# A change to a kernel

A Trainium2 kernel in raw Bass. Each change is traced through the code before it is run; then its result is given, and at the end why.

## The inputs

From the reference program:

~~~python
D_MODEL = 1024
BATCH = 1
SEQ = 256
DEPTH = 2
N_A = DEPTH // 2
N_B = DEPTH - N_A
CONV_W = 3
D_FF = 2816
N_HEADS = 16
N_KV_GROUPS = 4
HPG = N_HEADS // N_KV_GROUPS
HEAD_DIM = 64
CMP_LEN = 32
CMP_STRIDE = 16
CMP_HIDDEN = 128
SLC_LEN = 64
N_SEL = 16
WINDOW = 512
Q_BLOCK = 128
BAND = WINDOW + Q_BLOCK
N_BUCKETS = 32
MAX_DISTANCE = 128
N_KV_SLOTS = 6
EPS = 1e-6
NEG = -1e30
kernel_name = 'yoco_shortconv_nsa_hybrid'
_drawn_inputs = setup_inputs
def setup_inputs(seed: int = 0) -> dict:
    key = jax.random.key(seed)
    k = jax.random.split(key, 20)
    def nrm(kk, shape, scale):
        return jax.random.normal(kk, shape, jnp.float32) * scale
    def gain(kk, shape):
        return 1.0 + 0.02 * jax.random.normal(kk, shape, jnp.float32)
    d, f, hd = D_MODEL, D_FF, N_HEADS * HEAD_DIM
    return {
        'x': nrm(k[0], (BATCH, SEQ, d), 1.0),
        'mix_norm': gain(k[1], (DEPTH, d)),
        'a_w_in': nrm(k[2], (N_A, d, 3 * d), d ** -0.5),
        'a_conv': nrm(k[3], (N_A, CONV_W, d), CONV_W ** -0.5),
        'a_w_out': nrm(k[4], (N_A, d, d), d ** -0.5),
        'ffn_norm': gain(k[5], (DEPTH, d)),
        'ffn_up': nrm(k[6], (DEPTH, d, 2 * f), d ** -0.5),
        'ffn_conv': nrm(k[7], (DEPTH, CONV_W, 2 * f), CONV_W ** -0.5),
        'ffn_down': nrm(k[8], (DEPTH, f, d), f ** -0.5),
        'kv_norm': gain(k[9], (d,)),
        'w_kv': nrm(k[10], (d, N_KV_SLOTS * N_KV_GROUPS * HEAD_DIM), d ** -0.5),
        'cmp_pe': nrm(k[11], (2, CMP_LEN, HEAD_DIM), 0.1),
        'cmp_w1': nrm(k[12], (2, CMP_LEN * HEAD_DIM, CMP_HIDDEN), (CMP_LEN * HEAD_DIM) ** -0.5),
        'cmp_b1': nrm(k[13], (2, CMP_HIDDEN), 0.02),
        'cmp_w2': nrm(k[14], (2, CMP_HIDDEN, HEAD_DIM), CMP_HIDDEN ** -0.5),
        'b_w_qg': nrm(k[15], (N_B, d, hd + 3 * N_HEADS), d ** -0.5),
        'b_w_o': nrm(k[16], (N_B, hd, d), hd ** -0.5),
        'rel_bias': nrm(k[17], (N_BUCKETS, N_HEADS), 0.5),
        'final_norm': gain(k[18], (d,)),
    }
def setup_inputs(seed=0):
    import zlib
    import numpy as np
    out = dict(_drawn_inputs(seed))
    spreads = {}
    factors = {'ffn_norm': 3.358, 'kv_norm': 8.0, 'cmp_pe': 11.04, 'cmp_b1': 47.85, 'final_norm': 8.418}
    for name, (base, spread) in spreads.items():
        noise = np.random.default_rng([zlib.crc32(name.encode()), seed]).standard_normal(out[name].shape)
        drawn = base * np.exp(spread * noise) if base else spread * noise
        out[name] = jnp.asarray(drawn.astype(out[name].dtype))
    for name, factor in factors.items():
        out[name] = (out[name] * factor).astype(out[name].dtype)
    return out
~~~

## The kernel

This version passes the check below. Parts that the changes do not touch are left out, as marked.

~~~python
import math
from contextlib import ExitStack
import numpy as np
import concourse.bass as bass
from concourse import mybir
ALU = mybir.AluOpType
ACT = mybir.ActivationFunctionType
F32 = mybir.dt.float32
F32R = mybir.dt.float32r
P = 128
D = 1024
T = 256
KT = D // P
F = 2816
FU = F // P
AU = D // P
HEADS = 16
GROUPS = 4
HPG = HEADS // GROUPS
HD = 64
CL, CS = 32, 16
NC = (T - CL) // CS + 1
BUCKETS = 32
MAXD = 128
EPS = 1e-6
NEG = -1e30
PW = 1024
PAR = {}
_at = 0
for _name, _n in (("gains", 6 * KT), ("a_taps", 3 * AU), ("f_taps", 2 * 2 * FU * 3), ("pe", 2 * 16),
                  ("b1", 2), ("w2", 2 * HD)):
    PAR[_name] = _at
    _at += _n
NPAR = _at
GAIN = {"mix0": 0, "ffn0": 1, "kv": 2, "mix1": 3, "ffn1": 4, "final": 5}
B_ORDER = ([("cmp", t) for t in range(4)] + [("key", t) for t in range(4)] + [("val", t) for t in range(4)]
           + [("w1", 0), ("gate", 0), ("w1", 1), ("q", 0), ("w1", 2), ("q", 1), ("w1", 3)] + [("q", t) for t in range(2, 8)]
           + [("o", t) for t in range(8)])
NB = len(B_ORDER)
UP_SLOTS, DOWN_SLOTS = 6, 3
AHEAD = 6
O_FIRST = B_ORDER.index(("o", 0))
Q_BEFORE = 5
Q_ROUND = {1: 5, 4: 6, 7: 7}
def q_index(t):
    return B_ORDER.index(("q", t))
NC0 = (P - CL) // CS + 1
def plan_pieces():
    order = [("a", "up", u, c) for u in range(AU) for c in range(3)]
    order += [("f0", "up", u, c) for u in range(FU) for c in range(2)]
    order += [("b", "up", b, 0) for b in range(NB)]
    order += [("f1", "up", u, c) for u in range(FU) for c in range(2)]
    downs = [("a", "down", u, 0) for u in range(AU)] + [("f0", "down", u, 0) for u in range(FU)]
    downs += [("f1", "down", u, 0) for u in range(FU)]
    table = {}
    for keys in (order, downs):
        used, turns = {}, {}
        for n, key in enumerate(keys):
            st, kind, u, c = key
            if kind == "up":
                slot = {"a": 3 * (u % 2) + c, "b": (u + 2) % 6}.get(st, 2 * (u % 3) + c)
            else:
                slot = UP_SLOTS + (u % 2 if st == "a" else u % 3)
            turns[slot] = turns.get(slot, 0) + 1
            table[key] = dict(n=n, slot=slot, turn=turns[slot], prev=used.get(slot))
            used[slot] = n
    return table
def bucket_of(dist):
    half = BUCKETS // 2
    if dist < half:
        return dist
    large = half + int(np.float32(np.log(np.float32(dist) / np.float32(half))) / np.float32(math.log(MAXD / half))
                       * np.float32(BUCKETS - half))
    return min(large, BUCKETS - 1)
def one_hot_of_distances():
    hot = np.zeros((BUCKETS + 1, 512), np.float32)
    for m in range(511):
        hot[bucket_of(255 - m) if m <= 255 else BUCKETS, m] = 1.0
    return hot
def build(nc, xT, par, hot, rel, a_up, a_down, f_up, f_down, b_up, b_down, scratch, out):
    piece = plan_pieces()
    ctx = ExitStack()
    with ctx:
        def sb(name, shape, dt=F32):
            return ctx.enter_context(nc.sbuf_tensor(name, shape, dt))
        def sem(name):
            return ctx.enter_context(nc.semaphore(name))
# ... lines 88 to 91 left out
        gq_lo = sb("gq_lo", [P, KT, T], F32R)
        w_hi = sb("w_hi", [P, UP_SLOTS + DOWN_SLOTS, PW], F32R)
        w_lo = sb("w_lo", [P, UP_SLOTS + DOWN_SLOTS, PW], F32R)
        staged = sb("staged", [P, UP_SLOTS + 1, PW])
        bias = sb("bias", [P, HEADS, T])
        y = sb("y", [P, 2, 16 * 4 * NC], F32R)
# ... lines 98 to 103 left out
        eps = sb("eps", [P, 1])
        small = sb("small", [P, 320])
        work = sb("work", [P, 8560])
        def part(at, n, rows=P):
            return work[0:rows, at:at + n]
# ... lines 109 to 120 left out
        NS = 800
# ... lines 122 to 134 left out
        tiny = sb("tiny", [P, 1])
        bank = [ctx.enter_context(nc.psum_tensor(f"bank{i}", [P, 512], F32)) for i in range(8)]
# ... lines 137 to 140 left out
        hi_down, lo_down, used_down = sem("hi_down"), sem("lo_down"), sem("used_down")
# ... lines 142 to 163 left out
        NORM = {"a": 0, "f0": 1, "b": 2, "f1": 3, "end": 4}
        GAIN_OF = {"a": "mix0", "f0": "ffn0", "b": "kv", "f1": "ffn1"}
        LAST_PIECE = {"f0": (used_down, piece[("a", "down", AU - 1, 0)]["n"]), "b": (used_down, piece[("f0", "down", FU - 1, 0)]["n"]),
                      "f1": (used_up, piece[("b", "up", NB - 1, 0)]["n"]), "end": (used_down, piece[("f1", "down", FU - 1, 0)]["n"])}
        RSTD_AT = {"a": 2, "f0": 3, "b": 5, "f1": 6, "end": 7}
        def looped(i):
            return not isinstance(i, int)
        ROUNDS = 6
        def gain(name, kt):
            at = PAR["gains"] + GAIN[name] * KT + kt
            return params[:, at:at + 1]
        def tap(st, c, i, k, ring, which):
            if st == "a":
                at = PAR["a_taps"] + 3 * k + which + 3 * ring * i
            else:
                at = PAR["f_taps"] + 3 * ((int(st[1]) * 2 + c) * FU + k) + which + 3 * ring * i
            return params[:, bass.ds(at, 1)]
        def piece_of(st, kind, k, c):
            return piece[(st, kind, k, c)]
        def before(q, st, kind):
            if st[0] == "f" and kind == "down":
                return max(-1 if q["prev"] is None else q["prev"], q["n"] - DOWN_SLOTS)
            return q["prev"]
        def stride(st, kind):
            return {"a": {"up": 6, "down": 2}}.get(st, {"up": 6, "down": 3})[kind]
        blocks = [y[:], gx[:, :, 0:16 * 4 * NC]]
        hidden = [bank[6], bank[3]]
        def pair_bank(b):
            return bank[b // 2 % 3][:, b % 2 * T:(b % 2 + 1) * T]
        def q_bank(t):
            return bank[{0: 1, 1: 0, 2: 2}.get(t, 7)][:, 0:T]
        block = ctx.enter_context(nc.Block())
        @block.sync
        def _(sp):
            def load(st, kind, k, c, i=0):
                q = piece_of(st, kind, k, c)
                move = stride(st, kind) * i
                ring = 2 if st == "a" else 3
                s = min(q["slot"], UP_SLOTS)
                if kind == "up":
                    if q["prev"] is not None:
                        sp.wait_ge(lo_up, q["prev"] + 1 + move)
                elif q["n"] > 0:
                    sp.wait_ge(lo_down, q["n"] + move)
                unit = k + ring * i
                if st == "a":
                    src = a_up[unit, c] if kind == "up" else a_down[unit]
                elif st == "b":
                    src = b_up[k] if k < O_FIRST else b_down[k - O_FIRST]
                else:
                    src = f_up[int(st[1]), unit, c] if kind == "up" else f_down[int(st[1]), unit]
                n = 8 * 3 * HEADS if st == "b" and B_ORDER[k][0] == "gate" else PW
                sp.dma_start(staged[:, s, 0:n], src[:, 0:n]).then_inc(landed[s], 16)
            def ups(st, k, i=0):
                for c in range(3 if st == "a" else 2):
                    load(st, "up", k, c, i)
            ups("a", 0)
            ups("a", 1)
            load("a", "down", 0, 0)
            with sp.Fori(0, AU // 2 - 1) as i:
                for k in (2, 3):
                    ups("a", k, i)
                    load("a", "down", k - 1, 0, i)
            load("a", "down", AU - 1, 0)
            for st in ("f0", "f1"):
                ups(st, 0)
                load(st, "down", 0, 0)
                ups(st, 1)
                ups(st, 2)
                with sp.Fori(0, ROUNDS) as i:
                    for k in (3, 4, 5):
                        ups(st, k, i)
                        load(st, "down", k - 2, 0, i)
                ups(st, FU - 1)
                for k in range(FU - 3, FU):
                    load(st, "down", k, 0)
                if st == "f0":
                    for b in range(NB):
                        load("b", "up", b, 0)
            for b in range(4):
                sp.wait_ge(out_done, 2 * b + 2)
                sp.dma_start(out[:, 2 * b:2 * b + 2, :], x[:, 2 * b:2 * b + 2, :]).then_inc(stored, 16)
            sp.wait_ge(stored, 64)
        @block.gpsimd
        def _(pool):
            nc.gpsimd.memset(ones[:], 1.0).then_inc(consts_done, 1)
            nc.gpsimd.memset(ident[:], 0.0).then_inc(consts_done, 1)
            nc.gpsimd.memset(eps[:], EPS).then_inc(consts_done, 1)
            nc.gpsimd.memset(rowmask[:], 1.0).then_inc(consts_done, 1)
            pool.wait_ge(consts_done, 4)
            nc.gpsimd.affine_select(out=ident[:], in_=ident[:], compare_op=ALU.not_equal, fill=1.0, base=0,
                                    pattern=[[-1, P]], channel_multiplier=1).then_inc(consts_done, 1)
            nc.gpsimd.affine_select(out=rowmask[:], in_=rowmask[:], compare_op=ALU.is_ge, fill=0.0, base=P - CL,
                                    pattern=[[0, 1]], channel_multiplier=-1).then_inc(consts_done, 1)
            def norm(st):
                k = NORM[st]
                for b in range(1, 3):
                    pool.wait_ge(squared, 4 * k + b + 1)
                    if b > 1:
                        pool.wait_ge(summed, 2 * k + 1)
                    total = sumsq[:].rearrange("p h t -> p (h t)")
                    nc.gpsimd.tensor_tensor(total, total, squares[:, b % 2, :], ALU.add).then_inc(summed, 1)
            def pads(n):
                nc.gpsimd.memset(shifted[:, :, :, 0:2], 0.0).then_inc(padded, 1)
            pads(0)
            norm("a")
            pool.wait_ge(rows_copied, 1)
            pool.dma_start(scratch, rows_sb).then_inc(rows_stored, 16)
            pool.wait_ge(rows_stored, 16)
            diagonals = bass.AP(tensor=scratch.tensor, offset=0, ap=[[1, P], [384, HEADS], [1, T]])
            pool.dma_start(bias[:], diagonals).then_inc(bias_landed, 16)
            norm("f0")
            norm("b")
            for j in range(2):
                pool.wait_ge(tokens_shifted, j + 1)
                if j:
                    pool.wait_ge(block_lo_done, 1)
                tok, pe_j = tokens[:, j, 0, 0:1], params[:, PAR["pe"] + 16 * j:PAR["pe"] + 16 * j + 16]
                tok = bass.AP(tensor=tok.tensor, offset=tok.offset, ap=[tok.ap[0], [2, 16], [T, GROUPS], [CS, NC]])
                pe_j = pe_j.unsqueeze(2).unsqueeze(3).to_broadcast([P, 16, GROUPS, NC])
                nc.gpsimd.tensor_tensor(block_in.rearrange("p (i g c) -> p i g c", i=16, g=GROUPS), tok, pe_j,
                                        ALU.add).then_inc(block_done, 1)
                pool.wait_ge(block_hi_done, j + 1)
                nc.gpsimd.tensor_tensor(blocks[j][:, 1, :], block_in, blocks[j][:, 0, :].bitcast(F32),
                                        ALU.subtract).then_inc(block_lo_done, 1)
            pool.wait_ge(block_lo_done, 2)
            nc.gpsimd.memset(soft[:, :, NC0:NC], 0.0).then_inc(zeroed, 1)
            for e in range(HEADS):
                pool.wait_ge(weighted, e + 1)
                for n in NARROW:
                    at, w = SPANS[n]
                    q = nc.gpsimd.tensor_scalar(soft[:, e % 3, at:at + w], soft[:, e % 3, at:at + w],
                                                stats[:, e % 3, 18 + n:19 + n], None, ALU.mult)
                q.then_inc(normed, 1)
            pool.wait_ge(headed, HEADS)
            pads(1)
            norm("f1")
            norm("end")
        @block.scalar
        def _(act):
# ... lines 304 to 306 left out
            for b in range(4):
                act.dma_start(x[:, 2 * b:2 * b + 2, :], xT[:, 2 * b:2 * b + 2, :]).then_inc(x_landed[b], 16)
            def lead(st, kind, k, c, i=0):
                q = piece_of(st, kind, k, c)
                move = stride(st, kind) * i
                s = min(q["slot"], UP_SLOTS)
                hi, used = (hi_up, used_up) if kind == "up" else (hi_down, used_down)
                if kind == "up":
                    act.wait_ge(landed[s], 16 * q["turn"] + 16 * i)
                else:
                    act.wait_ge(landed[s], 16 * (q["n"] + 1) + 16 * move)
                last = before(q, st, kind)
                if last is not None and last >= 0:
                    act.wait_ge(used, last + 1 + move)
                n = 8 * 3 * HEADS if st == "b" and B_ORDER[k][0] == "gate" else PW
                nc.scalar.activation(w_hi[:, q["slot"], 0:n], staged[:, s, 0:n], ACT.Copy).then_inc(hi, 1)
            def norm(st, first=False, meanwhile=()):
                k = NORM[st]
                for b in range(4):
                    if first:
                        act.wait_ge(x_landed[b], 16)
                    else:
                        act.wait_ge(x_new, 4 * (k - 1) + b + 1)
                    if first and b == 0:
                        act.wait_ge(par_landed, 16)
                    if st != "end":
                        for kt in (2 * b, 2 * b + 1):
                            nc.scalar.activation(gx_hi[:, kt, :], x[:, kt, :], ACT.Copy,
                                                 scale=gain(GAIN_OF[st], kt)).then_inc(gx_hi_done, 1)
                    if b == 3:
                        act.wait_ge(summed, 2 * k + 1)
                    dst = sumsq[:].rearrange("p h t -> p (h t)") if b == 0 else squares[:, b % 2, :]
                    nc.scalar.activation(dst, x[:, 2 * b:2 * b + 2, :].rearrange("p k t -> p (k t)"),
                                         ACT.Square).then_inc(squared, 1)
                nc.scalar.activation(tiny[:, 0:1], eps[:], ACT.Sqrt)
                for q in meanwhile:
                    lead(*q)
                act.wait_ge(norm_summed, k + 1)
                q = nc.scalar.activation(deviation, bank[3][:, 0:T], ACT.Sqrt, bias=eps[:], scale=1.0 / D)
                if st == "b":
                    q = nc.scalar.activation(rstd_t[:, 2:4], bank[3][:, T:T + 2], ACT.Sqrt, bias=eps[:], scale=1.0 / D)
                q.then_inc(deviated, 1)
            def step(st, k, ahead, i=0):
                ring = 2 if st == "a" else 3
                r = k % ring
                u = k + ring * i
                early, middle, late = ahead
                for q in early:
                    lead(*q)
                for c in range(1 if st == "a" else 2):
                    if c == 0:
                        act.wait_ge(scaled[st], u + 1)
                    nc.scalar.activation(conv[:, r, c, :], shifted[:, r, c, 2:2 + T], ACT.Copy,
                                         scale=tap(st, c, i, k, ring, 2)).then_inc(tapped[st], 1)
                for q in middle:
                    lead(*q)
                if st != "a":
                    act.wait_ge(convolved[st], 4 * u + 3)
                    nc.scalar.activation(conv[:, r, 0, :], conv[:, r, 0, :], ACT.Silu).then_inc(silued[st], 1)
                act.wait_ge(y_done[st], u + 1)
                q = piece_of(st, "down", k, 0)
                back = {"a": 2, "f0": 3, "f1": 3}[st]
                if k >= back or looped(i):
                    act.wait_ge(used_down, q["n"] - back + 1 + stride(st, "down") * i)
                nc.scalar.activation(y_hi[:, r * T:(r + 1) * T], conv[:, r, 1, :], ACT.Copy).then_inc(y_hi_done[st], 1)
                for q in late:
                    lead(*q)
            def stage(st, nxt):
                if st == "a":
                    step(st, 0, AHEAD_A(0))
                    step(st, 1, AHEAD_A(1))
                    with act.Fori(0, 2) as i:
                        for k in (2, 3):
                            step(st, k, AHEAD_A(k, i), i)
                else:
                    step(st, 0, ([(st, "down", 1, 0)], [], []))
                    with act.Fori(0, ROUNDS) as i:
                        for k in (1, 2, 3):
                            step(st, k, AHEAD_F(st, k, i), i)
                    step(st, 19, AHEAD_F(st, 19))
                units = AU if st == "a" else FU
                step(st, units - 2, (nxt[0][0:1], nxt[0][1:2], [(st, "down", units - 1, 0)]))
                step(st, units - 1, ([], [], nxt[1]))
            lead("a", "up", 0, 0)
            norm("a", first=True, meanwhile=START_A)
            stage("a", [UPS("f0", 0), UPS("f0", 1)])
            norm("f0", meanwhile=UPS("f0", 2))
            lead("f0", "down", 0, 0)
            stage("f0", [B_PIECES(0, 2), B_PIECES(2, 4)])
            norm("b", meanwhile=B_PIECES(4, 6))
            for kt in range(KT):
                nc.scalar.activation(gq_hi[:, kt, :], x[:, kt, :], ACT.Copy, scale=gain("mix1", kt)).then_inc(gq_hi_done, 1)
            UB = piece[("b", "up", 0, 0)]["n"]
            for b, (what, t) in enumerate(B_ORDER):
                if b in (2, 4):
                    j = b // 2 - 1
                    act.wait_ge(b_evacuated, 2 * j + 2)
                    nc.scalar.activation(tokens[HD:P, j, :, 0:T - 1], tokens[0:HD, j, :, 1:T], ACT.Copy).then_inc(tokens_shifted, 1)
                if b in (6, 12):
                    j = 0 if b == 6 else 1
                    act.wait_ge(block_done, j + 1)
# ... lines 408 to 418 left out
                if (what, t) == ("q", 2):
                    act.wait_ge(gelu_step, 3)
                    nc.scalar.activation(gelu[:, 3, :], gelu[:, 2, :], ACT.Tanh, scale=math.sqrt(2 / math.pi)).then_inc(gelu_tanh, 1)
                lead("b", "up", b + AHEAD, 0)
                if (what, t) == ("q", Q_BEFORE - 1):
                    break
            for e in range(HEADS + 4):
# ... lines 426 to 436 left out
                                                 bias=stats[:, e % 3, 6 + n:7 + n], accum_out=stats[:, e % 3, 12 + n:13 + n])
                    q.then_inc(exped, 1)
                if 2 <= e < HEADS + 2:
                    h = e - 2
                    act.wait_ge(turned0, h + 1)
                    if h >= 2:
                        act.wait_ge(headed, h - 1)
                    nc.scalar.activation(probsT[:, h % 2, 0:512], bank[4][:], ACT.Copy).then_inc(probs0, 1)
                if e in Q_ROUND:
                    lead("b", "up", q_index(Q_ROUND[e]) + AHEAD, 0)
            for q in WHILE_O:
                lead(*q)
            norm("f1", meanwhile=UPS("f1", 2))
            lead("f1", "down", 0, 0)
            stage("f1", [[], []])
            norm("end")
        @block.vector
        def _(dve):
            def rest(st, kind, k, c, i=0):
                q = piece_of(st, kind, k, c)
                move = stride(st, kind) * i
                s = min(q["slot"], UP_SLOTS)
                hi, lo = (hi_up, lo_up) if kind == "up" else (hi_down, lo_down)
                dve.wait_ge(hi, q["n"] + 1 + move)
                n = 8 * 3 * HEADS if st == "b" and B_ORDER[k][0] == "gate" else PW
                nc.vector.tensor_tensor(w_lo[:, q["slot"], 0:n], staged[:, s, 0:n], w_hi[:, q["slot"], 0:n].bitcast(F32),
                                        ALU.subtract).then_inc(lo, 1)
            def norm(st, first=False, meanwhile=()):
                k = NORM[st]
                def residual(b):
                    if b < 3:
                        dve.wait_ge(acc_done, 3 * (k - 1) + b + 1)
                    else:
                        done, n = LAST_PIECE[st]
                        dve.wait_ge(done, n + 1)
                    xb = x[:, 2 * b:2 * b + 2, :].rearrange("p k t -> p (k t)")
                    nc.vector.tensor_tensor(xb, xb, bank[4 + b][:], ALU.add).then_inc(x_new, 1)
                if not first:
                    residual(0)
                    residual(1)
                for b in range(4):
                    if st != "end":
                        for kt in (2 * b, 2 * b + 1):
                            dve.wait_ge(gx_hi_done, 8 * k + kt + 1)
                            if first:
                                dve.wait_ge(par_landed, 16)
                                dve.wait_ge(x_landed[b], 16)
                            nc.vector.scalar_tensor_tensor(gx_lo[:, kt, :], x[:, kt, :], gain(GAIN_OF[st], kt),
                                                           gx_hi[:, kt, :].bitcast(F32), ALU.mult, ALU.subtract).then_inc(gx_lo_done, 1)
                    if not first and b < 2:
                        residual(b + 2)
                for q in meanwhile:
                    rest(*q)
                dve.wait_ge(deviated, k + 1)
                nc.vector.reciprocal(rstd[:], deviation).then_inc(rstd_done, 1)
                if st == "a":
                    dve.wait_ge(rstd_done, 1)
                    nc.vector.tensor_tensor(rstd2, rstd[:], rstd[:], ALU.mult).then_inc(rstd_done, 1)
                elif st == "b":
                    nc.vector.reciprocal(rstd_t[:, 0:2], rstd_t[:, 2:4]).then_inc(rstd_done, 1)
                dve.wait_ge(rstd_done, RSTD_AT[st])
            def step(st, k, ahead, i=0):
                ring = 2 if st == "a" else 3
                r = k % ring
                u = k + ring * i
                early, middle, late = ahead
                last = piece_of(st, "up", k, 2 if st == "a" else 1)
                dve.wait_ge(used_up, last["n"] + 1 + stride(st, "up") * i)
                if st == "a":
                    nc.vector.tensor_tensor(shifted[:, r, 1, 2:2 + T], bank[2 * r][:, 0:T], rstd[:], ALU.mult)
                    nc.vector.tensor_tensor(conv[:, r, 1, :], bank[2 * r][:, T:2 * T], rstd2, ALU.mult).then_inc(convolved[st], 1)
                    dve.wait_ge(convolved[st], 3 * u + 1)
                    nc.vector.tensor_tensor(shifted[:, r, 0, 2:2 + T], bank[2 * r + 1][:, 0:T], conv[:, r, 1, :],
                                            ALU.mult).then_inc(scaled[st], 1)
                    halves, per, off = 1, 3, 1
                else:
                    nc.vector.tensor_tensor(shifted[:, r, :, 2:2 + T], bank[r][:].rearrange("p (c t) -> p c t", c=2),
                                            rstd[:].unsqueeze(1).to_broadcast([P, 2, T]), ALU.mult).then_inc(scaled[st], 1)
                    halves, per, off = 2, 4, 0
                for q in early:
                    rest(*q)
                for c in range(halves):
                    dve.wait_ge(tapped[st], halves * u + c + 1)
                    nc.vector.scalar_tensor_tensor(conv[:, r, c, :], shifted[:, r, c, 1:1 + T], tap(st, c, i, k, ring, 1),
                                                   conv[:, r, c, :], ALU.mult, ALU.add).then_inc(convolved[st], 1)
                for c in range(halves):
                    dve.wait_ge(convolved[st], per * u + off + c + 1)
                    nc.vector.scalar_tensor_tensor(conv[:, r, c, :], shifted[:, r, c, 0:T], tap(st, c, i, k, ring, 0),
                                                   conv[:, r, c, :], ALU.mult, ALU.add).then_inc(convolved[st], 1)
                for q in middle:
                    rest(*q)
                dve.wait_ge(convolved[st], per * u + per)
                if st == "a":
                    nc.vector.tensor_tensor(conv[:, r, 1, :], conv[:, r, 0, :], shifted[:, r, 1, 2:2 + T],
                                            ALU.mult).then_inc(y_done[st], 1)
                else:
                    dve.wait_ge(silued[st], u + 1)
                    nc.vector.tensor_tensor(conv[:, r, 1, :], conv[:, r, 0, :], conv[:, r, 1, :],
                                            ALU.mult).then_inc(y_done[st], 1)
                dve.wait_ge(y_hi_done[st], u + 1)
                nc.vector.tensor_tensor(y_lo[:, r * T:(r + 1) * T], conv[:, r, 1, :], y_hi[:, r * T:(r + 1) * T].bitcast(F32),
                                        ALU.subtract).then_inc(y_lo_done[st], 1)
                for q in late:
                    rest(*q)
            def stage(st, nxt):
                if st == "a":
                    step(st, 0, AHEAD_A(0))
                    step(st, 1, AHEAD_A(1))
                    with dve.Fori(0, 2) as i:
                        for k in (2, 3):
                            step(st, k, AHEAD_A(k, i), i)
                else:
                    step(st, 0, ([(st, "down", 1, 0)], [], []))
                    with dve.Fori(0, ROUNDS) as i:
                        for k in (1, 2, 3):
                            step(st, k, AHEAD_F(st, k, i), i)
                    step(st, 19, AHEAD_F(st, 19))
                units = AU if st == "a" else FU
                step(st, units - 2, (nxt[0][0:1], nxt[0][1:2], [(st, "down", units - 1, 0)]))
                step(st, units - 1, ([], [], nxt[1]))
            nc.vector.memset(table_sb[BUCKETS:BUCKETS + 1, :], NEG).then_inc(table_done, 1)
            dve.wait_ge(rows_done, 1)
            nc.vector.tensor_copy(rows_sb, bank[4][0:HEADS, 0:384]).then_inc(rows_copied, 1)
            rest("a", "up", 0, 0)
            norm("a", first=True, meanwhile=START_A)
            dve.wait_ge(padded, 1)
            stage("a", [UPS("f0", 0), UPS("f0", 1)])
            norm("f0", meanwhile=UPS("f0", 2))
            rest("f0", "down", 0, 0)
            stage("f0", [B_PIECES(0, 2), B_PIECES(2, 4)])
            norm("b", meanwhile=B_PIECES(4, 6))
            UB = piece[("b", "up", 0, 0)]["n"]
            def query(t):
                dve.wait_ge(used_up, UB + q_index(t) + 1)
                nc.vector.scalar_tensor_tensor(backwards(qT[:, t, :]), q_bank(t).rearrange("p (k t) -> p k t", k=2), HD ** -0.5,
                                               rstd[:].rearrange("p (k t) -> p k t", k=2), ALU.mult, ALU.mult).then_inc(b_evacuated, 1)
            for b, (what, t) in enumerate(B_ORDER):
                if what in ("cmp", "key"):
                    dve.wait_ge(used_up, UB + b // 2 * 2 + 2)
                    src = pair_bank(b)
                if what == "cmp":
                    j, a = t // 2, t % 2
# ... lines 579 to 581 left out
                    q.then_inc(b_evacuated, 1)
                elif what == "key":
                    nc.vector.tensor_tensor(keysT[:, t % 2, t // 2, :], src, rstd[:], ALU.mult).then_inc(b_evacuated, 1)
                if what == "key":
# ... lines 586 to 602 left out
                if (what, t) == ("w1", 2):
# ... lines 604 to 610 left out
                    first = gate[:, 0, 0:3 * HEADS:3]
                    nc.vector.tensor_scalar(first, first, rowmask[:], None, ALU.mult).then_inc(gate_done, 1)
                z, a1, a2, th, hid = (gelu[:, n, :] for n in range(5))
                if (what, t) == ("w1", 3):
# ... lines 615 to 638 left out
            for e in range(HEADS + 4):
# ... lines 640 to 656 left out
                if e - 1 in Q_ROUND:
                    query(Q_ROUND[e - 1])
                    rest("b", "up", q_index(Q_ROUND[e - 1]) + AHEAD, 0)
                if e >= 5 and e % 2 == 1:
                    i = (e - 5) // 2
# ... lines 662 to 677 left out
                        q = nc.vector.tensor_scalar(soft[:, r, at:at + w], soft[:, r, at:at + w], stats[:, r, 18 + n:19 + n],
                                                    None, ALU.mult)
                    q.then_inc(normed_far, 1)
                if 2 <= e < HEADS + 2:
                    g = e - 2
                    dve.wait_ge(turned1, g + 1)
                    if g >= 2:
                        dve.wait_ge(headed, g - 1)
                    nc.vector.tensor_copy(probsT[:, g % 2, 512:768], bank[5][:, 0:T])
                    nc.vector.tensor_copy(probsT[0:NC, g % 2, 768:1024], bank[5][0:NC, T:2 * T]).then_inc(probs1, 1)
            for q in WHILE_O:
                rest(*q)
            norm("f1", meanwhile=UPS("f1", 2))
            rest("f1", "down", 0, 0)
            dve.wait_ge(padded, 2)
            stage("f1", [[], []])
            norm("end")
            for kt in range(KT):
                nc.vector.scalar_tensor_tensor(x[:, kt, :], x[:, kt, :], gain("final", kt), rstd[:], ALU.mult,
                                               ALU.mult).then_inc(out_done, 1)
        @block.tensor
        def _(pe):
            def three(out_ap, whi, wlo, xhi, xlo, start, stop):
                nc.tensor.matmul(out_ap, whi, xhi, start=start, stop=False, skip_group_check=True)
                nc.tensor.matmul(out_ap, whi, xlo, start=False, stop=False, skip_group_check=True)
                return nc.tensor.matmul(out_ap, wlo, xhi, start=False, stop=stop, skip_group_check=True)
            def product(q, dst, xh, xl, first, move=0, fresh=None, hi_sem=None):
                s = q["slot"]
                pe.wait_ge(lo_up, q["n"] + 1 + move)
                for kt in range(KT):
                    if fresh is not None:
                        pe.wait_ge(fresh, hi_sem + kt + 1)
                    mm = three(dst, w_hi[:, s, kt * P:kt * P + P], w_lo[:, s, kt * P:kt * P + P],
                               xh[:, kt, :], xl[:, kt, :], first and kt == 0, kt == KT - 1)
                mm.then_inc(used_up, 1)
            def up_place(st, k, c):
                if st == "a":
                    b, half = 2 * (k % 2) + c // 2, c % 2
                else:
                    b, half = k % 3, c
                return bank[b][:, half * T:(half + 1) * T], half == 0
            def up(st, k, i=0):
                fresh = (gx_lo_done, 8 * NORM[st]) if k == 0 else (None, None)
                ring = 2 if st == "a" else 3
                if k >= ring:
                    pe.wait_ge(scaled[st], k - ring + 1 + ring * i)
                move = stride(st, "up") * i
                for c in range(3 if st == "a" else 2):
                    dst, first = up_place(st, k, c)
                    product(piece_of(st, "up", k, c), dst, gx_hi, gx_lo, first, move, *fresh)
            def together(st, todo):
                for q, dst, first in todo:
                    pe.wait_ge(lo_up, q["n"] + 1)
                for kt in range(KT):
                    pe.wait_ge(gx_lo_done, 8 * NORM[st] + kt + 1)
                    if kt == KT - 1:
                        norm(st)
                    for q, dst, first in todo:
                        s = q["slot"]
                        mm = three(dst, w_hi[:, s, kt * P:kt * P + P], w_lo[:, s, kt * P:kt * P + P], gx_hi[:, kt, :],
                                   gx_lo[:, kt, :], first and kt == 0, kt == KT - 1)
                        if kt == KT - 1:
                            mm.then_inc(used_up, 1)
            def share(first, last, s, yh, yl):
                for m in range(KT):
                    mm = three(bank[4 + m // 2][:, (m % 2) * T:(m % 2 + 1) * T], w_hi[:, s, m * P:m * P + P],
                               w_lo[:, s, m * P:m * P + P], yh, yl, first and m % 2 == 0, last)
                    if last and m in (1, 3, 5):
                        mm.then_inc(acc_done, 1)
                return mm
            def down(st, k, i=0):
                ring = 2 if st == "a" else 3
                r = k % ring
                q = piece_of(st, "down", k, 0)
                pe.wait_ge(y_lo_done[st], k + 1 + ring * i)
                pe.wait_ge(lo_down, q["n"] + 1 + stride(st, "down") * i)
                first = not looped(i) and k == 0
                last = not looped(i) and k == (AU if st == "a" else FU) - 1
                share(first, last, q["slot"], y_hi[:, r * T:(r + 1) * T], y_lo[:, r * T:(r + 1) * T]).then_inc(used_down, 1)
            def norm(st):
                k = NORM[st]
                pe.wait_ge(summed, 2 * k + 2)
                pe.wait_ge(squared, 4 * k + 4)
                if k == 0:
                    pe.wait_ge(consts_done, 6)
                parts = [sumsq[:, 0, :], sumsq[:, 1, :], squares[:, 1, 0:T], squares[:, 1, T:2 * T]]
                for h, sq in enumerate(parts):
                    mm = nc.tensor.matmul(bank[3][:, 0:T], ones[:], sq, start=h == 0, stop=h == 3, skip_group_check=True)
                if st == "b":
                    for t in range(2):
                        for h, sq in enumerate(parts):
                            mm = nc.tensor.matmul(bank[3][:, T + t:T + t + 1], sq[:, t * P:t * P + P], ones[:, 0:1],
                                                  start=False, stop=h == 3, skip_group_check=True)
                mm.then_inc(norm_summed, 1)
            def stage(st):
                if st == "a":
                    up(st, 0)
                    norm(st)
                    pe.wait_ge(deviated, 1)
                    up(st, 1)
                    down(st, 0)
                    with pe.Fori(0, AU // 2 - 1) as i:
                        for k in (2, 3):
                            up(st, k, i)
                            down(st, k - 1, i)
                    down(st, AU - 1)
                else:
                    together(st, [(piece_of(st, "up", k, c), *up_place(st, k, c)) for k in range(2) for c in range(2)])
                    up(st, 2)
                    down(st, 0)
                    with pe.Fori(0, ROUNDS) as i:
                        for k in (3, 4, 5):
                            up(st, k, i)
                            down(st, k - 2, i)
                    up(st, FU - 1)
                    for k in range(FU - 3, FU):
                        down(st, k)
            pe.wait_ge(hot_landed, 32)
            pe.wait_ge(table_done, 1)
            nc.tensor.matmul(bank[4][0:HEADS, 0:384], table_sb, hot_sb[:, 0:384], start=True, stop=True).then_inc(rows_done, 1)
            stage("a")
            stage("f0")
            UB = piece[("b", "up", 0, 0)]["n"]
            def queries(t):
                if t == 3:
                    pe.wait_ge(gate_done, 1)
                elif t > 3:
                    pe.wait_ge(b_evacuated, 8 + t)
                product(piece_of("b", "up", q_index(t), 0), q_bank(t), gq_hi, gq_lo, True)
            def compressed():
                pe.wait_ge(hidden_done, 1)
                hid = gelu[:, 4, :]
                w2 = params[:, PAR["w2"]:PAR["w2"] + 2 * HD]
                nc.tensor.matmul(bank[6][0:HD, 128:188], w2[:, 0:HD], hid[:, 0:60], start=True, stop=True)
                for g in range(GROUPS):
                    mm = nc.tensor.matmul(bank[6][0:NC, 256 + HD * g:256 + HD * g + HD], hid[:, 60 + NC * g:60 + NC * g + NC],
                                          w2[:, HD:2 * HD], start=True, stop=True)
                mm.then_inc(cmp_mm, 1)
# ... lines 816 to 925 left out
            for i in range(8):
                q = piece_of("b", "up", O_FIRST + i, 0)
                pe.wait_ge(lo_up, q["n"] + 1)
                share(i == 0, i == 7, q["slot"], gx_hi[:, i, :], gx_lo[:, i, :]).then_inc(used_up, 1)
            stage("f1")
            norm("end")
SPANS = [(0, NC0), (16, NC), (32, P), (32 + P, T), (32 + P + T, P), (32 + 2 * P + T, T)]
NARROW, WIDE = (0, 1, 2, 4), (3, 5)
def head_of(e):
    i, p = e // 2, e % 2
    return (2 * (i // HPG) + p) * HPG + i % HPG
def backwards(ap):
    return ap.rearrange("p (k t) -> p k t", k=2)[:, :, ::-1]
def UPS(st, k, i=0):
    return [(st, "up", k, c, i) for c in range(3 if st == "a" else 2)]
def B_PIECES(a, b):
    return [("b", "up", k, 0) for k in range(a, b)]
def AHEAD_A(k, i=0):
    up = UPS("a", k + 2, i)
    return up[:1], up[1:], [("a", "down", k + 1, 0, i)]
def AHEAD_F(st, k, i=0):
    up = UPS(st, k + 2, i)
    return up[:1], up[1:], [(st, "down", k + 1, 0, i)]
START_A = UPS("a", 0)[1:] + UPS("a", 1) + [("a", "down", 0, 0)]
WHILE_O = B_PIECES(NB - 2, NB) + UPS("f1", 0) + UPS("f1", 1)
def kernel(x, mix_norm, a_w_in, a_conv, a_w_out, ffn_norm, ffn_up, ffn_conv, ffn_down, kv_norm, w_kv, cmp_pe,
           cmp_w1, cmp_b1, cmp_w2, b_w_qg, b_w_o, rel_bias, final_norm):
    import concourse.bacc as bacc
    from concourse.bass_utils import run_bass_kernel_spmd as run
    c = lambda a: np.ascontiguousarray(np.asarray(a))
    tiles = lambda w, n: c(np.asarray(w).reshape(KT, P, n, P).transpose(2, 1, 0, 3)).reshape(n, P, PW)
    feat = lambda v: np.asarray(v).reshape(-1, P).T
    hd = HEADS * HD
    gains = np.concatenate([feat(v) for v in (mix_norm[0], ffn_norm[0], kv_norm, mix_norm[1], ffn_norm[1], final_norm)], 1)
    a_taps = np.asarray(a_conv)[0].reshape(3, AU, P).transpose(2, 1, 0).reshape(P, -1)
    f_taps = np.asarray(ffn_conv).reshape(2, 3, 2 * FU, P).transpose(3, 0, 2, 1).reshape(P, -1)
    pe = np.asarray(cmp_pe).reshape(2, 16, P).transpose(2, 0, 1).reshape(P, -1)
    w2 = np.asarray(cmp_w2).transpose(1, 0, 2).reshape(P, -1)
    par = np.concatenate([gains, a_taps, f_taps, pe, np.asarray(cmp_b1).T, w2], 1)
    a_up = tiles(np.asarray(a_w_in)[0], 3 * AU).reshape(3, AU, P, PW).transpose(1, 0, 2, 3)
    f_up = np.stack([tiles(w, 2 * FU).reshape(2, FU, P, PW).transpose(1, 0, 2, 3) for w in np.asarray(ffn_up)])
    kv = np.asarray(w_kv).reshape(D, 6, GROUPS * HD)
    kv_tiles = lambda s: list(tiles(kv[:, s], 2))
    val = np.concatenate([kv[:, 3], kv[:, 5]], 1).reshape(4, 2, P, 512).transpose(0, 2, 1, 3).reshape(4, P, PW)
    w1 = np.asarray(cmp_w1).reshape(2, 2, 8, P, P).transpose(0, 1, 3, 2, 4).reshape(4, P, PW)
    qg = np.asarray(b_w_qg)[0]
    heads = [head_of(e) for e in range(HEADS)]
    q = tiles(qg[:, :hd].reshape(D, HEADS, HD)[:, heads].reshape(D, hd), 8)
    g = np.zeros((P, PW), qg.dtype)
    g[:, :8 * 3 * HEADS] = qg[:, hd:].reshape(KT, P, 3 * HEADS).transpose(1, 0, 2).reshape(P, -1)
    sets = {"cmp": kv_tiles(0) + kv_tiles(1), "key": kv_tiles(2) + kv_tiles(4), "val": list(val), "w1": list(w1),
            "gate": [g], "q": list(q)}
    b_up = np.stack([sets[what][t] for what, t in B_ORDER[:O_FIRST]])
    b_down = np.asarray(b_w_o)[0].reshape(HEADS, HD, D)[heads].reshape(8, P, PW)
    arrays = {
        "xT": np.asarray(x)[0].T.reshape(KT, P, T).transpose(1, 0, 2), "par": par, "hot": one_hot_of_distances(),
        "rel": rel_bias, "a_up": a_up, "a_down": np.asarray(a_w_out)[0].reshape(AU, P, PW), "f_up": f_up,
        "f_down": np.asarray(ffn_down).reshape(2, FU, P, PW), "b_up": b_up, "b_down": b_down,
    }
    arrays = {k: c(v) for k, v in arrays.items()}
    nc = bacc.Bacc("TRN2", target_bir_lowering=False, num_devices=1)
    args = [nc.dram_tensor(f"in_{k}", v.shape, F32, kind="ExternalInput").ap() for k, v in arrays.items()]
    scratch = nc.dram_tensor("bias_rows", [HEADS, 384], F32, kind="Internal").ap()
    out = nc.dram_tensor("out", (P, KT, T), F32, kind="ExternalOutput").ap()
    build(nc, *args, scratch, out)
    r = run(nc, [{f"in_{k}": v for k, v in arrays.items()}], core_ids=[0])
    return c(r.results[0]["out"].transpose(2, 1, 0)).reshape(1, T, D)
~~~

## The check

Each version is built for the chip and then run in the instruction-level simulator with its race detector on. The run must end, and the outputs must be finite and agree with the reference within bounds. A version can fail by a data race, a semaphore race, a deadlock, NaN or inf, wrong values, a read of memory that it has not written, or a refusal by the build. The simulator fills memory that was never written with NaN and refuses most reads of bytes that still belong to an earlier tile.

## Change 1, to the kernel above

~~~diff
--- before.py
+++ after.py
@@ -60,7 +60,7 @@
             if kind == "up":
                 slot = {"a": 3 * (u % 2) + c, "b": (u + 2) % 6}.get(st, 2 * (u % 3) + c)
             else:
-                slot = UP_SLOTS + (u % 2 if st == "a" else u % 3)
+                slot = UP_SLOTS + (u % 3 if st != "a" else 2 if u == AU - 1 else u % 2)
             turns[slot] = turns.get(slot, 0) + 1
             table[key] = dict(n=n, slot=slot, turn=turns[slot], prev=used.get(slot))
             used[slot] = n
@@ -203,7 +203,7 @@
                 if kind == "up":
                     if q["prev"] is not None:
                         sp.wait_ge(lo_up, q["prev"] + 1 + move)
-                elif q["n"] > 0:
+                elif q["n"] > 0 or looped(i):
                     sp.wait_ge(lo_down, q["n"] + move)
                 unit = k + ring * i
                 if st == "a":
@@ -217,29 +217,41 @@
             def ups(st, k, i=0):
                 for c in range(3 if st == "a" else 2):
                     load(st, "up", k, c, i)
+            def b_pieces(first, last):
+                for b in range(first, last):
+                    load("b", "up", b, 0)
             ups("a", 0)
             ups("a", 1)
-            load("a", "down", 0, 0)
-            with sp.Fori(0, AU // 2 - 1) as i:
+            for k in (2, 3):
+                ups("a", k)
+                load("a", "down", k - 2, 0)
+            with sp.Fori(1, AU // 2 - 1) as i:
                 for k in (2, 3):
                     ups("a", k, i)
-                    load("a", "down", k - 1, 0, i)
+                    load("a", "down", k - 2, 0, i)
+            ups("f0", 0)
+            load("a", "down", AU - 2, 0)
+            ups("f0", 1)
             load("a", "down", AU - 1, 0)
             for st in ("f0", "f1"):
-                ups(st, 0)
                 load(st, "down", 0, 0)
-                ups(st, 1)
                 ups(st, 2)
+                load(st, "down", 1, 0)
                 with sp.Fori(0, ROUNDS) as i:
                     for k in (3, 4, 5):
                         ups(st, k, i)
-                        load(st, "down", k - 2, 0, i)
+                        load(st, "down", k - 1, 0, i)
                 ups(st, FU - 1)
-                for k in range(FU - 3, FU):
-                    load(st, "down", k, 0)
                 if st == "f0":
-                    for b in range(NB):
-                        load("b", "up", b, 0)
+                    b_pieces(0, 4)
+                load(st, "down", FU - 2, 0)
+                if st == "f0":
+                    b_pieces(4, 6)
+                load(st, "down", FU - 1, 0)
+                if st == "f0":
+                    b_pieces(6, NB)
+                    ups("f1", 0)
+                    ups("f1", 1)
             for b in range(4):
                 sp.wait_ge(out_done, 2 * b + 2)
                 sp.dma_start(out[:, 2 * b:2 * b + 2, :], x[:, 2 * b:2 * b + 2, :]).then_inc(stored, 16)
@@ -346,6 +358,8 @@
                 if st == "b":
                     q = nc.scalar.activation(rstd_t[:, 2:4], bank[3][:, T:T + 2], ACT.Sqrt, bias=eps[:], scale=1.0 / D)
                 q.then_inc(deviated, 1)
+                if st[0] == "f":
+                    nc.scalar.activation(tiny[:, 0:1], eps[:], ACT.Silu)
             def step(st, k, ahead, i=0):
                 ring = 2 if st == "a" else 3
                 r = k % ring
@@ -378,21 +392,22 @@
                     with act.Fori(0, 2) as i:
                         for k in (2, 3):
                             step(st, k, AHEAD_A(k, i), i)
+                    step(st, AU - 2, (nxt[0:1], nxt[1:2], [("a", "down", AU - 2, 0), ("a", "down", AU - 1, 0)] + nxt[2:3]))
+                    step(st, AU - 1, ([], nxt[3:], []))
                 else:
-                    step(st, 0, ([(st, "down", 1, 0)], [], []))
+                    step(st, 0, NOTHING)
                     with act.Fori(0, ROUNDS) as i:
                         for k in (1, 2, 3):
                             step(st, k, AHEAD_F(st, k, i), i)
-                    step(st, 19, AHEAD_F(st, 19))
-                units = AU if st == "a" else FU
-                step(st, units - 2, (nxt[0][0:1], nxt[0][1:2], [(st, "down", units - 1, 0)]))
-                step(st, units - 1, ([], [], nxt[1]))
+                    early, middle, late = AHEAD_F(st, FU - 3)
+                    step(st, FU - 3, (early, middle, late + nxt[0:1]))
+                    step(st, FU - 2, (nxt[1:2], nxt[2:3], [(st, "down", FU - 1, 0)] + nxt[3:]))
+                    step(st, FU - 1, NOTHING)
             lead("a", "up", 0, 0)
             norm("a", first=True, meanwhile=START_A)
-            stage("a", [UPS("f0", 0), UPS("f0", 1)])
-            norm("f0", meanwhile=UPS("f0", 2))
-            lead("f0", "down", 0, 0)
-            stage("f0", [B_PIECES(0, 2), B_PIECES(2, 4)])
+            stage("a", UPS("f0", 0) + UPS("f0", 1))
+            norm("f0", meanwhile=SOON("f0"))
+            stage("f0", B_PIECES(0, 4))
             norm("b", meanwhile=B_PIECES(4, 6))
             for kt in range(KT):
                 nc.scalar.activation(gq_hi[:, kt, :], x[:, kt, :], ACT.Copy, scale=gain("mix1", kt)).then_inc(gq_hi_done, 1)
@@ -446,9 +461,8 @@
                     lead("b", "up", q_index(Q_ROUND[e]) + AHEAD, 0)
             for q in WHILE_O:
                 lead(*q)
-            norm("f1", meanwhile=UPS("f1", 2))
-            lead("f1", "down", 0, 0)
-            stage("f1", [[], []])
+            norm("f1", meanwhile=SOON("f1"))
+            stage("f1", [])
             norm("end")
         @block.vector
         def _(dve):
@@ -545,25 +559,26 @@
                     with dve.Fori(0, 2) as i:
                         for k in (2, 3):
                             step(st, k, AHEAD_A(k, i), i)
+                    step(st, AU - 2, (nxt[0:1], nxt[1:2], [("a", "down", AU - 2, 0), ("a", "down", AU - 1, 0)] + nxt[2:3]))
+                    step(st, AU - 1, ([], nxt[3:], []))
                 else:
-                    step(st, 0, ([(st, "down", 1, 0)], [], []))
+                    step(st, 0, NOTHING)
                     with dve.Fori(0, ROUNDS) as i:
                         for k in (1, 2, 3):
                             step(st, k, AHEAD_F(st, k, i), i)
-                    step(st, 19, AHEAD_F(st, 19))
-                units = AU if st == "a" else FU
-                step(st, units - 2, (nxt[0][0:1], nxt[0][1:2], [(st, "down", units - 1, 0)]))
-                step(st, units - 1, ([], [], nxt[1]))
+                    early, middle, late = AHEAD_F(st, FU - 3)
+                    step(st, FU - 3, (early, middle, late + nxt[0:1]))
+                    step(st, FU - 2, (nxt[1:2], nxt[2:3], [(st, "down", FU - 1, 0)] + nxt[3:]))
+                    step(st, FU - 1, NOTHING)
             nc.vector.memset(table_sb[BUCKETS:BUCKETS + 1, :], NEG).then_inc(table_done, 1)
             dve.wait_ge(rows_done, 1)
             nc.vector.tensor_copy(rows_sb, bank[4][0:HEADS, 0:384]).then_inc(rows_copied, 1)
             rest("a", "up", 0, 0)
             norm("a", first=True, meanwhile=START_A)
             dve.wait_ge(padded, 1)
-            stage("a", [UPS("f0", 0), UPS("f0", 1)])
-            norm("f0", meanwhile=UPS("f0", 2))
-            rest("f0", "down", 0, 0)
-            stage("f0", [B_PIECES(0, 2), B_PIECES(2, 4)])
+            stage("a", UPS("f0", 0) + UPS("f0", 1))
+            norm("f0", meanwhile=SOON("f0"))
+            stage("f0", B_PIECES(0, 4))
             norm("b", meanwhile=B_PIECES(4, 6))
             UB = piece[("b", "up", 0, 0)]["n"]
             def query(t):
@@ -687,10 +702,9 @@
                     nc.vector.tensor_copy(probsT[0:NC, g % 2, 768:1024], bank[5][0:NC, T:2 * T]).then_inc(probs1, 1)
             for q in WHILE_O:
                 rest(*q)
-            norm("f1", meanwhile=UPS("f1", 2))
-            rest("f1", "down", 0, 0)
+            norm("f1", meanwhile=SOON("f1"))
             dve.wait_ge(padded, 2)
-            stage("f1", [[], []])
+            stage("f1", [])
             norm("end")
             for kt in range(KT):
                 nc.vector.scalar_tensor_tensor(x[:, kt, :], x[:, kt, :], gain("final", kt), rstd[:], ALU.mult,
@@ -775,11 +789,14 @@
                     norm(st)
                     pe.wait_ge(deviated, 1)
                     up(st, 1)
-                    down(st, 0)
-                    with pe.Fori(0, AU // 2 - 1) as i:
+                    for k in (2, 3):
+                        up(st, k)
+                        down(st, k - 2)
+                    with pe.Fori(1, AU // 2 - 1) as i:
                         for k in (2, 3):
                             up(st, k, i)
-                            down(st, k - 1, i)
+                            down(st, k - 2, i)
+                    down(st, AU - 2)
                     down(st, AU - 1)
                 else:
                     together(st, [(piece_of(st, "up", k, c), *up_place(st, k, c)) for k in range(2) for c in range(2)])
@@ -942,11 +959,14 @@
     return [("b", "up", k, 0) for k in range(a, b)]
 def AHEAD_A(k, i=0):
     up = UPS("a", k + 2, i)
-    return up[:1], up[1:], [("a", "down", k + 1, 0, i)]
+    return up[:1], up[1:], [("a", "down", k, 0, i)]
 def AHEAD_F(st, k, i=0):
     up = UPS(st, k + 2, i)
     return up[:1], up[1:], [(st, "down", k + 1, 0, i)]
-START_A = UPS("a", 0)[1:] + UPS("a", 1) + [("a", "down", 0, 0)]
+def SOON(st):
+    return [(st, "down", 0, 0)] + UPS(st, 2) + [(st, "down", 1, 0)]
+NOTHING = ([], [], [])
+START_A = UPS("a", 0)[1:] + UPS("a", 1)
 WHILE_O = B_PIECES(NB - 2, NB) + UPS("f1", 0) + UPS("f1", 1)
 def kernel(x, mix_norm, a_w_in, a_conv, a_w_out, ffn_norm, ffn_up, ffn_conv, ffn_down, kv_norm, w_kv, cmp_pe,
            cmp_w1, cmp_b1, cmp_w2, b_w_qg, b_w_o, rel_bias, final_norm):
~~~

### Trace

**Step 1. The diff, hunk by hunk.**
- `plan_pieces`: the last a-stage down weight (u = 7) moves from w slot 7 to slot 8.
- SP `load`: a looped down load with n = 0 now also waits on `lo_down`.
- SP order: a-stage downs trail ups by two units, f-stage downs by one. f0 up 0 and 1 move before the last a downs, b pieces 0 to 5 mix with f0 downs 20 and 21, and f1 up 0 and 1 follow the b pieces.
- ACT `norm`: a Silu into `tiny` for f0 and f1.
- ACT and DVE `stage`: the tails are rewritten, `nxt` becomes a flat list, step 0 of f takes `NOTHING`, and `SOON` replaces the up 2 and down 0 leads.
- PE stage a: `down(k - 2)` follows `up(k)`.
- Helpers: `AHEAD_A` asks for down k, and `START_A` drops down 0.

**Step 2. Slot 8 and the down table.** a downs have n = 0..7, in slots 6,7,6,7,6,7,6,8. Piece 7 has `prev` None, and `before` returns that for a, so ACT does not wait on `used_down`. Can it overwrite live weights? No earlier key has slot 8, so nothing was there.

f0 down 0 (n 8, slot 6): prev 6, n-3 = 5, wait `used_down` >= 7. Down 1 (n 9, slot 7): prev 5, n-3 = 6, wait >= 7, and slot 7's last user is a 5. Down 2 (n 10, slot 8): prev 7, wait >= 8. f1 down 0 (n 30, slot 6): prev 29 (unit 21), wait >= 30. Down 1 (slot 7): prev 27, n-3 = 28, wait >= 29. Down 2: prev 28, n-3 = 29, wait >= 30. Each covers its slot's last reader.

Looped a pieces use slots 6 and 7 up to unit 5 only. Units 6 and 7 are static, so no loop computes slot 7 for unit 7.

**Step 3. SP and `staged[:, 6]` in stage a.** Static: ups 2, down 0 (no wait, first user), ups 3, down 1 (`lo_down` >= 1). Loop i = 1: ups 4, piece 0 with move 2: unit 0+2 = 2, wait >= 0+2. Next ups 5, unit 3, wait >= 3. Loop i = 2: units 4 and 5, waits 4 and 5. After it, down 6 waits 6 and down 7 waits 7. Without `or looped(i)` units 2 and 4 would have had no wait; the new condition closes that. Ups reach unit 3+2*2 = 7, inside `AU`.

One load per staged slot is in flight, because each waits for the previous `lo`. The DMA semaphore warning of the Trainium skill (DMA: two transfers in flight sharing one semaphore) does not apply.

**Step 4. ACT and DVE consumption in stage a.** `START_A` covers up 0 and 1. Step 0: ups 2, down 0. Step 1: ups 3, down 1. Loop steps 2 to 5: ups 4 to 7, downs 2 to 5. Step 6: f0 up (0,0), (0,1), then downs 6, 7, f0 up (1,0). Step 7: f0 up (1,1) in the middle. So `hi_up`, `lo_up`, `hi_down` and `lo_down` advance in n order, which their waits assume. Both engines list the same sequence.

Does the SP order agree? SP issues f0 up 0, down 6, f0 up 1, down 7. The f0 ups need `lo_up` of a units 6 and 7 (slot 2 prev n 20, slot 3 prev n 21), all processed by step 5. Down 7 needs `lo_down` >= 7, which `rest` of down 6 gives, just before in DVE's late list. ACT's next lead waits on `landed[6]` >= 128, while DVE needs only `hi_down` >= 7. No cycle.

**Step 5. PE in stage a against the y ring.** PE: up 0, norm, up 1, up 2, down 0, up 3, down 1, loop to up 7, down 5, then downs 6, 7. ACT step u writes `y_hi` half u%2 after `used_down` >= u-1, that is down u-2. Step 2 wants down 0, which PE issues after up 2; up 2 was led in step 0 and needs `scaled` >= 1. Down 0 needs `y_lo_done` >= 1 and the weight led late in step 0. Middle trip, step 5 wants down 3: after up 5, led in step 3. Step 7 wants down 5: after up 7, led in step 5 and needing `scaled` >= 6. Lead of down 6 wants `used_down` >= 5, down 4, after up 6. All are satisfiable.

`first` is true only for static k = 0; looped k = 0 gives False through `not looped(i)`. `last` is at static k = 7, so `acc_done` still fires. Loop waits: i = 1, k = 2: `y_lo_done` >= 3, `lo_down` >= 3, which is unit 2. Correct. Bank 4, read into `rows_sb`, is first accumulated after a `y_lo_done` wait, later than that copy.

**Step 6. f0 start.** `SOON`: down 0, up 2, down 1. SP: down 0 (wait `lo_down` >= 8), up 2, down 1 (wait 9). The orders match. ACT's `used_down` >= 7 already holds, since x_new b = 3 needed `used_down` >= 8. PE's `together` needs up 0 and 1, which stage a processed, `gx_lo`, which DVE finishes before `meanwhile`, and, through `norm`, `squared` and `summed`, whose squares ACT also issues before `meanwhile`. So `norm_summed` does not depend on the added leads. Does step 0 lose down 1? It is now in `SOON` for both engines. The removed `lead`/`rest` of down 0 are there too, for f0 and f1.

**Step 7. f loop and tail.** SP loop: ups 3..20, downs 2..19; ACT steps 1..18 take the same. i = 0: down 2 waits `lo_down` >= 10; i = 5: down 19 waits n 12+15 = 27. Step 1 late: down 2 wants `used_down` >= 8. Step 18 late: down 19 wants down 16, before PE's down 17.

Tail: ACT takes up 21, down 20, b0, b1, b2, down 21, b3, then b4 and b5 in norm b. SP: up 21, b0..b3, down 20, b4, b5, down 21, b6. Can SP stick on a b piece ahead of down 20? b0..b3 use slots 2,3,4,5, with prevs f0 units 19 and 20, whose `lo_up` comes by step 18. b4 and b5 (slots 0 and 1) need unit 21's `lo_up`, reached in step 19's early and middle, before down 20. Down 21 needs `lo_down` >= 29, from down 20. b6 (slot 2) needs b0. Nothing loops back.

On w slots, b3 in step 20 wants `used_up` of up (20,1), issued by PE ahead of down 18, so it is reachable.

**Step 8. f1.** SP loads f1 up 0 and 1 after the 33 b pieces, then down 0, up 2, down 1, as ACT consumes them through `WHILE_O` and `SOON`. up (2,0) takes slot 4, whose prev is b32; `LAST_PIECE["f1"]` is that same piece, so x_new had it. With `nxt` empty the slices are empty and downs 20, 21 remain. SP then leads to the `out_done` waits.

**Step 9. The Silu on `tiny`.** It writes [P,1] in SBUF and reads `eps`, as the Sqrt before it does. Is the second write of `tiny` ordered with the first? Both are ACT instructions, and the leads in `meanwhile` between them order them: DVE waits for `hi_down` of down 0, SP waits for the `lo_down` that follows before it loads down 1, and ACT waits for that load on `landed[6]` before the Silu. Nothing reads `tiny`. The `deviated` increment sits on the previous instruction, so its count stays one per norm. Lines 304 to 306 of ACT are left out and may hold the wait for `eps`; the passing Sqrt with `bias=eps[:]` stands before the Silu on that queue.

**Step 10. Weighing.** Slots, staging counts, load order and PE order agree for both loop families and at the tails. The riskiest new access is the write of a down 7 into slot 8 and its reuse by f0 down 2, closed by `max(-1 if q["prev"] is None else q["prev"], q["n"] - DOWN_SLOTS)`, which asks for `used_down` >= 8. The riskiest order, SP's b pieces ahead of down 20, closes through the `lo_up` values reached in step 18. The forecast is a pass.

Verdict before the run: it passes the check (chance of passing: 92 in 100).

### Result

The version passed the check.

## Why change 1 passed

A near version failed with a data race:

~~~text
RaceCondition: Single-core race (core 0)
WRITE(staged) without proper synchronization with prior op WRITE(staged) that updates landed6 to 32, but this WRITE only waited on landed6 >= 16. Both are SDMA packets (numbered per (queue, engine) ring, over the whole run, in the order their producers registered them): prior is packets on HWDGE queue of SP (qSPDynamicHW) engines 0,1,2,3,4,5,6,7,8,9,10,11,12,13,14,15 (#13 on engine 0); current is packets on HWDGE queue of SP (qSPDynamicHW) engines 0,1,2,3,4,5,6,7,8,9,10,11,12,13,14,15 (#17 on engine 0): same ring (engine 0), but no packet from #13 up to (not including) #17 carries DMB or WB, a [cut]
[cut]
~~~

From that version to this one:

~~~diff
--- before.py
+++ after.py
@@ -204,5 +204,5 @@
                     if q["prev"] is not None:
                         sp.wait_ge(lo_up, q["prev"] + 1 + move)
-                elif q["n"] > 0:
+                elif q["n"] > 0 or looped(i):
                     sp.wait_ge(lo_down, q["n"] + move)
                 unit = k + ring * i
~~~

The likeliest break was the peeled a-stage loop on SP. Peeling makes the looped call `load("a", "down", k - 2, 0, i)` use base piece 0 when `k` is 2. Its `q["n"]` is 0, yet at i = 1 it loads unit 2 and at i = 2 unit 4, into `staged[:, 6]`.

The near version has only `elif q["n"] > 0:`, so those loads wait for nothing. SP's last relevant wait is then `lo_down` >= 1, made for piece 1, and it implies only that `landed[6]` reached 16. Unit 2 can therefore be written while piece 1, which brings the count to 32, is still landing. The message says the same: prior write "updates landed6 to 32", current "only waited on landed6 >= 16". The pair is likely pieces 1 and 2.

With `or looped(i)`, `sp.wait_ge(lo_down, q["n"] + move)` asks for 2 and 4, so each previous piece has been read by `rest`. In the passing kernel the loop used `k - 1`, base pieces 1 and 2, so the old test never skipped a looped load.

The rule comes from the message and from the DMA page of the Trainium skill: two DMA writes of the same bytes on one queue are not ordered by the queue; a wait on the earlier one's completion, or on its reader, orders them.

The trace in hindsight. The forecast was right. Step 3 decided it: it recounts the looped waits as 2, 3, 4, 5 and says that without the new condition "units 2 and 4 would have had no wait", which is what the near run showed for unit 2. Step 9 touches left-out ACT lines and says so, resting instead on the Sqrt that already read `eps` earlier on that queue. The result settles, for the simulator, the doubts over deadlock in the reordered b pieces and f0 downs (step 7) and over reuse of slot 8 (step 2). The chip was not run.

To carry over. When loop trips are peeled or a looped index is shifted, recheck each guard that tests the base piece's number (`q["n"] > 0`), since a base of 0 inside a loop is the first user only on trip 0. Two DMA loads into one staging slot need a wait on the earlier one's reader, which has itself waited for the earlier one's completion.
